# A change to a kernel

A Trainium2 kernel in raw Bass for eight cores. Each change is traced through the code before it is run; then its result is given, and at the end why.

## The inputs

From the reference program:

~~~python
D_MODEL = 1024
BATCH = 1
SEQ = 512
DEPTH = 1
FOX_HEADS = 16
FOX_HEAD_DIM = 64
FOX_WIDTH = FOX_HEADS * FOX_HEAD_DIM
Q_BLOCK = 128
FORGET_BIAS_CENTER = 3.0
GLA_HEADS = 4
GLA_KEY_DIM = D_MODEL // 2
GLA_VAL_DIM = D_MODEL
GLA_HK = GLA_KEY_DIM // GLA_HEADS
GLA_HV = GLA_VAL_DIM // GLA_HEADS
GLA_GATE_RANK = 16
GLA_GATE_NORMALIZER = 16.0
GLA_CHUNK = 64
SPLIT_SIZES = (FOX_WIDTH, FOX_WIDTH, FOX_WIDTH, FOX_HEADS,
               GLA_KEY_DIM, GLA_KEY_DIM, GLA_VAL_DIM, GLA_GATE_RANK, GLA_VAL_DIM,
               D_MODEL, D_MODEL)
IN_COLS = int(sum(SPLIT_SIZES))
SPLIT_POINTS = tuple(int(p) for p in np.cumsum(SPLIT_SIZES)[:-1])
PEER_HEADS = 8
PEER_NKEYS = 128
PEER_N_EXPERTS = PEER_NKEYS * PEER_NKEYS
PEER_QDIM = 256
PEER_HALF = PEER_QDIM // 2
PEER_TOPK = 16
PEER_TOKEN_CHUNK = 128
ALPHA = (2.0 * DEPTH) ** 0.25
BETA = (8.0 * DEPTH) ** -0.25
LN_EPS = 1e-5
RMS_EPS = 1e-6
kernel_name = 'fox_gla_peer_deepnorm_hybrid'
def setup_inputs(seed: int = 0) -> dict:
    key = jax.random.key(seed)
    ks = jax.random.split(key, 20)
    D = D_MODEL
    def nrm(k, shape, scale):
        return jax.random.normal(k, shape, jnp.float32) * scale
    x = nrm(ks[0], (BATCH, SEQ, D), 1.0)
    col_scale = (1.0, 1.0, BETA, 1.0, 1.0, 1.0, BETA, 1.0, 1.0, 1.0, 1.0)
    col_vec = jnp.concatenate([jnp.full((n,), s, jnp.float32) for n, s in zip(SPLIT_SIZES, col_scale)])
    w_in = nrm(ks[1], (DEPTH, D, IN_COLS), D ** -0.5) * col_vec
    b_fgate = FORGET_BIAS_CENTER + nrm(ks[2], (DEPTH, FOX_HEADS), 0.5)
    w_gla_g2 = nrm(ks[3], (DEPTH, GLA_GATE_RANK, GLA_KEY_DIM), GLA_GATE_RANK ** -0.5)
    b_gla_g2 = nrm(ks[4], (DEPTH, GLA_KEY_DIM), 0.1)
    gla_norm_g = 1.0 + nrm(ks[5], (DEPTH, GLA_HV), 0.05)
    w_br_fox = nrm(ks[6], (DEPTH, FOX_WIDTH, D), FOX_WIDTH ** -0.5 * BETA)
    w_br_gla = nrm(ks[7], (DEPTH, GLA_VAL_DIM, D), GLA_VAL_DIM ** -0.5 * BETA)
    w_o = nrm(ks[8], (DEPTH, D, D), D ** -0.5 * BETA)
    ln1_g = 1.0 + nrm(ks[9], (DEPTH, D), 0.05)
    ln1_b = nrm(ks[10], (DEPTH, D), 0.02)
    peer_wq = nrm(ks[11], (DEPTH, D, PEER_HEADS * PEER_QDIM), D ** -0.5)
    peer_subkeys = nrm(ks[12], (DEPTH, PEER_HEADS, 2, PEER_NKEYS, PEER_HALF), PEER_HALF ** -0.5)
    peer_u = nrm(ks[13], (DEPTH, PEER_N_EXPERTS, D), D ** -0.5)
    peer_v = nrm(ks[14], (DEPTH, PEER_N_EXPERTS, D), BETA)
    ln2_g = 1.0 + nrm(ks[15], (DEPTH, D), 0.05)
    ln2_b = nrm(ks[16], (DEPTH, D), 0.02)
    return {'x': x, 'w_in': w_in, 'b_fgate': b_fgate, 'w_gla_g2': w_gla_g2, 'b_gla_g2': b_gla_g2,
            'gla_norm_g': gla_norm_g, 'w_br_fox': w_br_fox, 'w_br_gla': w_br_gla, 'w_o': w_o,
            'ln1_g': ln1_g, 'ln1_b': ln1_b, 'peer_wq': peer_wq, 'peer_subkeys': peer_subkeys,
            'peer_u': peer_u, 'peer_v': peer_v, 'ln2_g': ln2_g, 'ln2_b': ln2_b}
def setup_inputs(seed=0):
    import zlib
    import numpy as np
    out = dict(_drawn_inputs(seed))
    spreads = {}
    factors = {'b_gla_g2': 3.095, 'gla_norm_g': 2.897, 'ln2_b': 2.86}
    for name, (base, spread) in spreads.items():
        noise = np.random.default_rng([zlib.crc32(name.encode()), seed]).standard_normal(out[name].shape)
        drawn = base * np.exp(spread * noise) if base else spread * noise
        out[name] = __import__('jax').numpy.asarray(drawn.astype(out[name].dtype))
    for name, factor in factors.items():
        out[name] = (out[name] * factor).astype(out[name].dtype)
    return out
~~~

## The kernel

This version passes the check below. Parts that the changes do not touch are left out, as marked.

~~~python
from contextlib import ExitStack
import concourse.bass as bass
from concourse import mybir
F32 = mybir.dt.float32
F32R = mybir.dt.float32r
BF16 = mybir.dt.bfloat16
U32 = mybir.dt.uint32
ALU = mybir.AluOpType
ACT = mybir.ActivationFunctionType
AX_X = mybir.AxisListType.X
CORES = 8
P = 128
D = 1024
T = 512
OWN = T // CORES
PAST = T - OWN
TB = T // P
KD = D // P
HALF = 512
COLS = 256
PIECE = KD // 2 * COLS
FOX_HEADS, FOX_DIM = 16, 64
PAIRS = FOX_HEADS // 2
GLA_HEADS, GLA_DK, GLA_DV = 4, 128, 256
SUB = 32
SUBS = OWN // SUB
GATE_NORM = 16.0
RANK = 16
PEER_HEADS, NKEYS, TOPK = 8, 128, 16
HEAD_GROUPS = PEER_HEADS // 2
PICKS = HEAD_GROUPS * TOPK
ALPHA = 2.0 ** 0.25
LN_EPS = 1e-5
RMS_EPS = 1e-6
MASKED = -1e30
LARGEST = 3.0e38
DECAY_CAP = 1e17
KB = 1024
ORDER = [(chunk[:-1], int(chunk[-1])) for chunk in """
    gk0 gk1 gq1 gq0 fk0 fq1 fq0 fq2 fq3 fv0 gog0 gog1 gog2 gog3 fk1 gv0 gv1 gv2 gv3 fv1 zg0 zg1 zf0 zf1 fk2 zg2 zg3
    bg3 bg2 fv2 zf2 zf3 fk3 bg0 bg1 fv3 bf0 bf1 bf2 bf3 wo0 wo1 wo2 wo3 wq0 wq1 wq2 wq3 wq4 wq5 wq6 wq7""".split()]
BY_KEY, BY_ROW, WHOLE = ("gk", "fk"), ("fv",), "wq"
AT = {chunk: n for n, chunk in enumerate(ORDER)}
BY_HALVES = ("bf", "wo")
def fox_head(i, e):
    return 2 * (i - i % 2) + i % 2 + 2 * e
def pieces():
    order = []
    for name, i in ORDER:
        if name not in BY_HALVES:
            order += [(name, i, 0), (name, i, 1)]
        elif i == 0:
            order += [(name, chunk, half) for half in range(2) for chunk in range(D // COLS)]
    return order
PIECE_ORDER = pieces()
PIECES = len(PIECE_ORDER)
BEHIND = {
    "gk0": "misc0", "gk1": "misc_fold0", "gq0": "pre0", "fk0": "gq_fold0", "fq0": "gla_decay0", "fq2": "x_lo0",
    "fv0": "gla_scores0 fq_fold0", "gog2": "gla_tokens0", "gog3": "scores0 scores1 exp0 exp1", "fk1": "probs0 probs1",
    "gv0": "values0 values1 scores2", "gv1": "scores3 exp2 exp3", "gv3": "gla_norm0 gates0", "fv1": "probs2 probs3",
    "zg0": "values2 values3", "fk2": "gla_turn0", "zg2": "scores4 scores5 exp4 exp5", "zg3": "gates1",
    "fv2": "probs4 probs5", "zf2": "values4 values5", "zf3": "gates2", "fk3": "scores6 scores7 exp6 exp7",
    "fv3": "probs6 probs7", "bf0": "values6 values7", "bf3": "merged_turn0 merged_turn1",
    "wo2": "wo_fold0 wo_fold1", "wo3": "wo_fold2 wo_fold3 x10", "wq1": "peer_scores0 x1_rows0",
    "wq6": "peer_scores1 peer_scores2", "wq7": "peer_scores3",
}
GLA_TURN_BEFORE = 4
EXTRAS = [[(step[:-1], int(step[-1])) for step in BEHIND.get(name + str(i), "").split()] for name, i in ORDER]
def unit_of(name, i, blk=0):
    return (name, 2 * i + blk) if name in BY_KEY + BY_ROW else (name, i if name in ("wo", "wq") else i // 2)
def units():
    begun, first, last = {}, {}, {}
    for n, (name, i, half) in enumerate(PIECE_ORDER):
        for blk in range(2):
            unit = unit_of(name, i, blk)
            begun.setdefault(unit, len(begun))
            first.setdefault(unit, n)
            last[unit] = n
    return begun, first, last
UNIT, FIRST_PIECE, LAST_PIECE = units()
DONE_ORDER = sorted(UNIT, key=lambda unit: (LAST_PIECE[unit], unit[1]))
FOLD_KINDS = ("gog", "zf", "zg", "gv")
GATE_KINDS = ("bf", "bg")
ENDING = [[unit for unit in DONE_ORDER if LAST_PIECE[unit] // 2 == n] for n in range(len(ORDER))]
RING = 4
GV_END = 2 * AT["gv", 3] + 2
def behind_step(step):
    return 2 * next(n for n, steps in enumerate(EXTRAS) if (step, 0) in steps) + 2
KEY_VALUE = [n for n, (name, _, _) in enumerate(PIECE_ORDER) if name in BY_KEY + BY_ROW]
PART_OF = {n: j for j, n in enumerate(KEY_VALUE)}
KV_END = KEY_VALUE[-1] + 1
KV_NEAR_END = KEY_VALUE[-3] + 1
SPLIT = 4
AHEAD = 3
EARLIER = {("fv", 2): 1}
SPLIT_AT = [[n for n in KEY_VALUE[2:] if max(n // 2 - AHEAD - EARLIER.get(ORDER[n // 2], 0), 0) == chunk]
            for chunk in range(len(ORDER))]
ZF_END, BG_END, SCORED = (2 * max(AT[unit] for unit in AT if unit[0] == name) + 2 for name in ("zf", "bg", "fk"))
WQ_FROM, WQ_LATE = 2 * AT["wq", 0], 2 * AT["wq", 2]
ONCE = {16: 0, 20: 1, 24: 2, 28: 3, 112: 4, 116: 5, 120: 6, 124: 7, 68: 10, 72: 11, 76: 12, 200: 13}
ROWS_END, GATE_END, TURN_END, DIFF_END = 4, 8, 13, 14
LAST_ONES = (184, 188, 192, 200, 168, 172, 160, 164, 176, 180, 40, 44)
SLOTS = [(kb, 0, "once") for kb in ONCE]
# ... lines 104 to 108 left out
SLOTS += [(84 + 4 * s, behind_step("gla_turn"), "gla_turned") for s in range(2)]
SLOTS += [(108, BG_END, "bg_used"), (184, ZF_END, "zf_used"), (200, ZF_END, "zf_folded")]
SLOTS += [(kb, SCORED, "scored") for kb in (0, 4, 8, 12, 188)]
SLOTS += [(kb, KV_NEAR_END, "kv_near_end") for kb in (152, 156, 168, 172)]
SLOTS += [(kb, KV_END, "kv_used") for kb in (160, 164, 176, 180, 40, 44)]
SLOT_KB = [kb for kb, _, _ in SLOTS]
def places():
    free = [since for _, since, _ in SLOTS]
    held = [None] * len(SLOTS)
    place, before = [], []
    for n in range(PIECES):
        if n in ONCE.values():
            s = next(s for s, (kb, _, what) in enumerate(SLOTS) if what == "once" and ONCE[kb] == n)
        else:
            def order(s):
                kb, _, what = SLOTS[s]
                kept = kb in LAST_ONES
                barred = what == "once" or (kb <= 12 and n >= WQ_FROM) or (kept and 2 * AT["bf", 0] <= n < WQ_LATE)
                return barred, n >= WQ_LATE and not kept, free[s], s
            s = min(range(len(SLOTS)), key=order)
        place.append(s)
        before.append(held[s])
        held[s] = n
        free[s] = n + 1 - (2 * AHEAD if n in PART_OF and n > 2 * AHEAD else 0)
    return place, before
PLACE, BEFORE = places()
GATHERS = [(group, k) for group in range(HEAD_GROUPS) for k in range(TOPK)]
TILES, TILES_KB, TILE_KB = 14, 64, 8
PICKED_AT = {(0, 0): 1, (0, 1): 2, (0, 8): 3, (1, 0): 4, (2, 0): 5, (3, 0): 6}
BATCHES = [(group, first, first + 4) for group in range(HEAD_GROUPS) for first in range(0, TOPK, 4)]
APART = len(GATHERS) - 4
MOST = 4
ROUTED_FIRST = 2
ROUTE_BEFORE = {1: 2, 3: 3}
START_WARMING, WARMING = 4, 3
X1_BANK = (7, 5)
WO_BANK = (6, 7, 4, 5)
class Steps:
    def __init__(self, eng, sem):
        self.eng, self.sem, self.total = eng, sem, 0
    def did(self, instruction):
        instruction.then_inc(self.sem, 1)
        self.total += 1
        return self.total
    def then(self, instruction):
        self.did(instruction)
        self.eng.wait_ge(self.sem, self.total)
def decoder_layer(nc, xT, x_rows, x_own, key_bias, w_pieces, w_small, b_fgate, w_g2, b_g2, gla_g, ln1_cols, subkeys,
                  uv_tab, ln2_g, ln2_b, out):
    c8 = nc.dram_tensor("c8_scratch", (FOX_HEADS, T), F32).ap()
    uv_rows = uv_tab.rearrange("e (h d) -> (e h) d", h=2)
    with ExitStack() as ctx:
        ctx.enter_context(nc.allow_non_contiguous_dma(reason="small parameter loads"))
        def sem(name):
            return ctx.enter_context(nc.semaphore(name))
        origin = (nc.sbuf_base + 31) // 32 * 32
        def at(name, shape, dt, kb):
            size = 2 if dt == BF16 else 4
            for n in shape[1:]:
                size *= n
            start = origin + int(kb * KB)
            assert start + size <= 229344, (name, start + size)
            return nc.alloc_sbuf_tensor_at(name, shape, dt, offset=start)
        XRAW = at("xT_raw", [P, KD, T], F32, 0)
        FK = at("fox_kT", [P, PAIRS, T], F32, 0)
        RRAW = at("x_rows_raw", [P, TB, D], F32, 16)
        FV = at("fox_v", [P, TB, D], F32, 16)
        XH = at("xT_hi", [P, KD, T], F32R, 32)
        XL = at("xT_lo", [P, KD, T], F32R, 48)
        RH = at("x_rows_hi", [P, TB, D], F32R, 64)
        RL = at("x_rows_lo", [P, TB, D], F32R, 80)
        pr = [at(f"probs{b}", [P, T], F32, 64 + 2 * b) for b in range(2)]
        PT = [at(f"probsT{b}", [P, TB, P], F32, 68 + 2 * b) for b in range(2)]
        FS = at("foxT", [P, PAIRS, OWN], F32, 72)
        ZF = at("fox_gate", [P, D], F32, 76)
        ZG = at("gla_gate", [P, D], F32, 80)
        OG = at("out_gate", [OWN, D], F32, 84)
        GO = at("gla_rows", [OWN, D], F32, 88)
        BR = at("fox_rows_gated", [P, D], F32, 92)
        GK = at("gla_kT", [P, GLA_HEADS, T], F32, 96)
        BS = at("decay_sum", [P, GLA_HEADS, T], F32, 104)
        MG = at("gla_rows_gated", [P, D], F32, 96)
        WR = at("w_o_rows", [P, D], F32, 100)
        gn_row = at("gla_norm_rows", [OWN, GLA_DV], F32, 92)
        squares = at("gla_squares", [OWN, D], F32, 104)
        GS = at("glaT", [P, KD, OWN], F32, 108)
# ... lines 195 to 197 left out
        AXS = at("gla_tokens", [P, GLA_HEADS, KD, OWN], F32, 112)
        raw = [at(f"piece_raw{s}", [P, PIECE], F32, kb) for s, kb in enumerate(SLOT_KB)]
        hi = [at(f"piece_hi{s}", [P, PIECE], F32R, 152 + 4 * s) for s in range(SPLIT)]
        lo = [at(f"piece_lo{s}", [P, PIECE], F32R, 152 + 4 * (SPLIT + s)) for s in range(SPLIT)]
        XS = at("x_ownT", [P, KD, OWN], F32, 184)
        BQ = at("fox_qT", [P, PAIRS, OWN], F32, 188)
        QR = at("q_rows", [P, D], F32, 192)
        GQR = at("gla_q_rows", [P, HALF], F32, 192)
# ... lines 206 to 214 left out
        ATH = at("gla_scores_hi", [P, TB, COLS], F32R, 96)
        ATL = at("gla_scores_lo", [P, TB, COLS], F32R, 100)
        cb = [at(f"c_rows{b}", [P, T], F32, 196 + 2 * b) for b in range(2)]
        ones = at("ones", [P, T], F32, 196)
        QT = at("q_tilde", [P, GLA_HEADS, OWN], F32, 200)
        QI = at("q_inter", [P, GLA_HEADS, OWN], F32, 201)
        KO = at("k_own", [P, SUBS, GLA_HEADS, OWN], F32, 202)
        fold_tmp = [at(f"fold_lo{b}", [OWN, HALF], F32, 200 + 2 * b) for b in range(2)]
        ident = at("ident", [P, P], F32, 204)
        FF = at("fold", [P, P], F32, 204.5)
# ... lines 225 to 241 left out
        MS = at("mergedT", [P, KD, OWN], F32, 32)
        XN = at("x_own_rows", [P, D], F32, 36)
# ... lines 244 to 249 left out
        XA = at("x1_scaled", [P, HALF], F32, 36)
        Y = at("y", [P, HALF], F32, 38)
        stats2 = at("ln2_stats", [P, 2, 6], F32, 56)
        sk = at("subkeysT", [P, 2 * PEER_HEADS, NKEYS], F32, 24)
        PQ = [at(f"peer_q_rows{b}", [P, HALF], F32, 8 + 2 * b) for b in range(2)]
# ... lines 255 to 278 left out
        PS = [ctx.enter_context(nc.psum_tensor(f"bank{b}", [P, HALF], F32)) for b in range(8)]
# ... lines 280 to 290 left out
        S = {name: sem(name) for name in names}
# ... lines 292 to 298 left out
        FOLD = {unit: n for n, unit in enumerate(u for u in DONE_ORDER if u[0] in FOLD_KINDS)}
        COPIED = {unit: n for n, unit in enumerate(u for u in DONE_ORDER if u[0] not in FOLD_KINDS + GATE_KINDS + BY_ROW)}
        GATED = {unit: n for n, unit in enumerate(u for u in DONE_ORDER if u[0] in GATE_KINDS)}
        def loaded(eng, n):
            earlier = [m for m in range(n) if PLACE[m] == PLACE[n]]
            eng.wait_ge(raw_loaded[PLACE[n]], 16 * (loads_before[PLACE[n]] + len(earlier) + 1))
        def gathered(eng, n):
            eng.wait_ge(tile_loaded[n % TILES], 16 * (n // TILES + 1))
        def gathered_v(eng, n):
            if n >= APART:
                eng.wait_ge(v_loaded[n - APART], 16)
            else:
                gathered(eng, n)
        def wait_unit(eng, unit):
            eng.wait_ge(S["piece_used"], LAST_PIECE[unit] + 1)
            return PS[UNIT[unit] % RING]
        def wait_read(eng, unit):
            name, i = unit
            if name in FOLD_KINDS:
                eng.wait_ge(S["fold_done"], FOLD[unit] + 1)
            elif name in GATE_KINDS:
                eng.wait_ge(S["m_made"], GATED[unit] + 1)
            elif name in BY_ROW:
                eng.wait_ge(S["fv_made"], i + 1)
            else:
                eng.wait_ge(S["copied"], COPIED[unit] + 1)
        block = ctx.enter_context(nc.Block())
        @block.sync
        def _(sp):
            def after(n):
                if n == 2 * AT["fv", 0] + 1:
                    sp.wait_ge(S["lo_made"], ROWS_END)
                    sp.dma_start(RRAW[:, :, :], x_rows.rearrange("(b p) d -> p b d", p=P)).then_inc(S["rows_loaded"], 16)
                if n == 2 * AT["wq", 1] + 1:
                    sp.wait_ge(S["piece_used"], KV_END)
                    sp.wait_ge(S["pv_full"], PAIRS)
                    sp.dma_start(sk[:, :, :], subkeys).then_inc(S["sk_loaded"], 16)
                    for dst, src in ((XN[0:OWN, :], x_own), (XN[OWN:P, :], x_own), (ln_cols[:, :, :], ln1_cols)):
                        sp.dma_start(dst, src).then_inc(S["late_loaded"], 16)
                if n == PIECES - 1:
                    sp.wait_ge(S["piece_used"], max(m for m in range(PIECES) if SLOT_KB[PLACE[m]] in (0, 4)) + 1)
                    for j, src in enumerate((ln2_g, ln2_b)):
                        sp.dma_start(ln2_rows[:, j, :], src).then_inc(S["ln2_loaded"], 16)
            def load_x(part):
                k = slice(2 * part, 2 * part + 2)
                sp.dma_start(XRAW[:, k, :], xT.rearrange("(k p) t -> p k t", p=P)[:, k, :]).then_inc(x_loaded[part], 16)
            for n in range(PIECES):
                if n == 0:
# ... lines 347 to 358 left out
                if before in PART_OF:
                    sp.wait_ge(S["lo_made"], PART_OF[before] + 1)
                elif before is not None:
                    sp.wait_ge(S["piece_used"], before + 1)
                elif SLOTS[PLACE[n]][2] == "decay":
                    sp.wait_ge(S["decay_made"], 2 * GLA_HEADS)
# ... lines 365 to 370 left out
                elif SLOTS[PLACE[n]][2] == "gv_used":
                    sp.wait_ge(S["piece_used"], GV_END)
                elif SLOTS[PLACE[n]][2] == "bg_used":
                    sp.wait_ge(S["piece_used"], BG_END)
                elif SLOTS[PLACE[n]][2] == "zf_used":
                    sp.wait_ge(S["piece_used"], ZF_END)
                elif SLOTS[PLACE[n]][2] == "zf_folded":
                    sp.wait_ge(S["fold_done"], len(FOLD))
                elif SLOTS[PLACE[n]][2] == "scored":
                    sp.wait_ge(S["s_full"], PAIRS)
                elif SLOTS[PLACE[n]][2] == "kv_near_end":
                    sp.wait_ge(S["piece_used"], KV_NEAR_END)
                elif SLOTS[PLACE[n]][2] == "kv_used":
                    sp.wait_ge(S["piece_used"], KV_END)
                sp.dma_start(raw[PLACE[n]][:, :], w_pieces[n, :, :]).then_inc(raw_loaded[PLACE[n]], 16)
                after(n)
            sp.wait_ge(S["y_made"], 1)
            sp.dma_start(out[:, 0:HALF], Y[0:OWN, :]).then_inc(S["y_stored"], 16)
            sp.wait_ge(S["y_stored"], 32)
        CONSTS = 10 + 1 + 3 + 2 + 3
        ONE_MADE = 7
        @block.gpsimd
        def _(pool):
            made = Steps(pool, S["consts_made"])
            made.did(pool.memset(ident[:, :], 0.0))
            made.did(pool.memset(FF[:, :], 0.0))
            made.did(pool.memset(fold_bf[:, :], 0.0))
            made.did(pool.memset(mask_bf[:, :], 0.0))
            made.did(pool.memset(maskT[:, :], 1.0))
            made.did(pool.memset(ones[:, :], 1.0))
            made.did(pool.memset(one_col[:, :], 1.0))
            made.did(pool.memset(eps_col[:, :], LN_EPS))
            made.did(pool.memset(BS[:, :, OWN:OWN + 1], 0.0))
            made.then(pool.memset(ff_sum[:, OWN:OWN + 1], 0.0))
            def diagonal(m, base, cols):
                return pool.affine_select(out=m[:, :], in_=m[:, :], compare_op=ALU.not_equal, fill=1.0, base=base,
                                          pattern=[[-1, cols]], channel_multiplier=1)
            made.did(diagonal(ident, 0, P))
            for base in (0, OWN, -OWN):
                made.then(diagonal(FF, base, P))
            for base in (0, OWN):
                made.then(diagonal(fold_bf, base, P))
            made.did(pool.affine_select(out=mask_bf[:, :], in_=mask_bf[:, :], compare_op=ALU.is_ge, fill=MASKED,
                                        base=0, pattern=[[-1, OWN]], channel_multiplier=1))
            made.did(pool.affine_select(out=maskT[0:OWN, :], in_=maskT[0:OWN, :], compare_op=ALU.is_ge, fill=0.0,
                                        base=0, pattern=[[1, OWN]], channel_multiplier=-1))
            made.did(pool.iota(iota[:, :], pattern=[[1, TOPK]], base=0, channel_multiplier=0,
                               allow_small_or_imprecise_dtypes=True))
            assert made.total == CONSTS
            for n, (g, k) in enumerate(GATHERS):
                if n < TILES:
                    start = TILES_KB + TILE_KB * n
                    here = [s for s, kb in enumerate(SLOT_KB) if start <= kb < start + TILE_KB]
                    last = max([m for m in range(PIECES) if PLACE[m] in here] + [KV_END])
                    pool.wait_ge(S["piece_used"], last + 1)
                else:
                    pool.wait_ge(S["v_used"], n - TILES + 1)
                if (g, k) in PICKED_AT:
                    pool.wait_ge(S["idx_made"], PICKED_AT[g, k])
                place = expert[:, g * TOPK + k:g * TOPK + k + 1]
                if n < APART:
                    pool.indirect_dma_start(out=tiles[n % TILES][:, :], out_offset=None, in_=uv_tab,
                                            in_offset=bass.IndirectOffsetOnAxis(ap=place, axis=0)
                                            ).then_inc(tile_loaded[n % TILES], 16)
                else:
                    pool.indirect_dma_start(out=tiles[n % TILES][:, 0:D], out_offset=None, in_=uv_rows,
                                            in_offset=bass.IndirectOffsetOnAxis(ap=row_of[:, 0, n - APART:n - APART + 1], axis=0)
                                            ).then_inc(tile_loaded[n % TILES], 16)
            for n in range(APART, len(GATHERS)):
                pool.indirect_dma_start(out=tiles[n % TILES][:, D:], out_offset=None, in_=uv_rows,
                                        in_offset=bass.IndirectOffsetOnAxis(ap=row_of[:, 1, n - APART:n - APART + 1], axis=0)
                                        ).then_inc(v_loaded[n - APART], 16)
        @block.scalar
        def _(act):
            steps = Steps(act, S["act_step"])
            def round_piece(n):
                loaded(act, n)
                j = PART_OF[n]
                if j >= SPLIT:
                    act.wait_ge(S["piece_used"], KEY_VALUE[j - SPLIT] + 1)
                act.activation(hi[j % SPLIT][:, :], raw[PLACE[n]][:, :], ACT.Copy).then_inc(S["hi_made"], 1)
            act.wait_ge(S["consts_made"], ONE_MADE)
            act.activation(spare[:, :], one_col[:, :], ACT.Copy)
            for k in range(KD):
                act.wait_ge(x_loaded[k // 2], 16)
                act.activation(XH[:, k, :], XRAW[:, k, :], ACT.Copy).then_inc(S["xh_made"], 1)
                if k == 1:
                    round_piece(0)
# ... lines 459 to 463 left out
            def load_c(u):
                for e in range(2):
                    act.dma_start(cb[u % 2][e * OWN:(e + 1) * OWN, :], c8[fox_head(u, e):fox_head(u, e) + 1, :].to_broadcast([OWN, T])
                                  ).then_inc(cb_loaded[u % 2], 16)
            def evacuate(name, i):
                if name in GATE_KINDS + BY_ROW:
                    return
                bank = wait_unit(act, (name, i))
                if name == "gk":
                    act.activation(GK[:, i, :], bank[:, :], ACT.Copy).then_inc(S["copied"], 1)
                elif name == "fk":
                    act.wait_ge(S["misc_full"], 1)
                    act.activation(FK[:, i, :], bank[:, :], ACT.Copy).then_inc(S["copied"], 1)
                elif name == "gq":
                    act.activation(GQR[:, :], bank[:, :], ACT.Copy).then_inc(S["copied"], 1)
                elif name == "fq":
                    if i == 0:
                        act.wait_ge(S["gq_full"], 1)
                    act.activation(QR[:, i * HALF:(i + 1) * HALF], bank[:, :], ACT.Copy).then_inc(S["copied"], 1)
                elif name == "wo":
                    act.activation(WR[:, i * COLS:(i + 1) * COLS], bank[:, 0:COLS], ACT.Copy).then_inc(S["copied"], 1)
                elif name == "wq":
                    g, e = i // 2, i % 2
                    if g >= 2:
                        act.wait_ge(S["qt_full"], g - 1)
                    act.activation(PQ[g % 2][:, e * COLS:(e + 1) * COLS], bank[:, 0:COLS], ACT.Copy).then_inc(S["copied"], 1)
                elif name in FOLD_KINDS:
                    f = FOLD[name, i]
# ... lines 492 to 613 left out
            def behind(chunk):
                for unit in ENDING[chunk]:
                    evacuate(*unit)
                for e in EXTRAS[chunk]:
                    extra(*e)
# ... lines 619 to 622 left out
            def gate_exp(g):
                act.wait_ge(S["best_made"], g + 1)
                act.activation(gate[:, g, :], gate[:, g, :], ACT.Exp, accum_out=gsum[:, g:g + 1]
                               ).then_inc(S["gate_exp"], 1)
# ... lines 627 to 631 left out
            for b, (g, first, end) in enumerate(BATCHES):
# ... lines 633 to 635 left out
                act.activation(coef[:, g, first:end], dots[:, g, first:end], ACT.Gelu).then_inc(S["gelu_made"], 1)
            act.wait_ge(S["gelu_made"], len(BATCHES))
            act.activation(spare[:, :], one_col[:, :], ACT.Sqrt)
            act.wait_ge(S["half_stats"], 1)
# ... lines 640 to 642 left out
            act.wait_ge(S["y_made"], 1)
            act.dma_start(out[:, HALF:D], Y[OWN:P, :]).then_inc(S["y_stored"], 16)
        @block.tensor
        def _(pe):
            BY_NUMBER = {n: unit for unit, n in UNIT.items()}
            def unit_bank(unit, piece):
                n = UNIT[unit]
                if n >= RING and FIRST_PIECE[unit] == piece:
                    wait_read(pe, BY_NUMBER[n - RING])
                return PS[n % RING]
            def by_key(n, name, i, half):
                s = PART_OF[n] % SPLIT
                for blk in range(2):
                    bank = unit_bank((name, 2 * i + blk), n)
                    for kk in range(4):
                        k, c = 4 * half + kk, slice(kk * COLS + blk * P, kk * COLS + (blk + 1) * P)
                        for part, (w, x) in enumerate(((hi, XH), (hi, XL), (lo, XH))):
                            mm = pe.matmul(bank[:, :], w[s][:, c], x[:, k, :], start=(k == 0 and part == 0),
                                           stop=(k == KD - 1 and part == 2))
                mm.then_inc(S["piece_used"], 1)
            def first_keys(n, name, i, half):
                s = PART_OF[n] % SPLIT
                pe.wait_ge(S["hi_made"], n + 1)
                for kk in range(4):
                    k = 4 * half + kk
                    for part, (w, x, made) in enumerate(((hi, XH, "xh_made"), (hi, XL, "xl_made"), (lo, XH, None))):
# ... lines 669 to 672 left out
                        for blk in range(2):
                            bank = unit_bank((name, 2 * i + blk), n)
                            mm = pe.matmul(bank[:, :], w[s][:, kk * COLS + blk * P:kk * COLS + (blk + 1) * P], x[:, k, :],
                                           start=(k == 0 and part == 0), stop=(k == KD - 1 and part == 2))
                mm.then_inc(S["piece_used"], 1)
            def by_row(name, i):
                for pair in range(2):
                    bank = unit_bank((name, 2 * i + pair), 2 * AT[name, i])
                    for t2 in range(2):
                        last = pair == 1 and t2 == 1
                        t = slice((2 * pair + t2) * P, (2 * pair + t2 + 1) * P)
                        for k in range(KD):
                            s = PART_OF[2 * AT[name, i] + k // 4] % SPLIT
                            c = slice(k % 4 * COLS, (k % 4 + 1) * COLS)
                            for part, (w, x) in enumerate(((hi, XH), (hi, XL), (lo, XH))):
                                mm = pe.matmul(bank[:, t2 * COLS:(t2 + 1) * COLS], x[:, k, t], w[s][:, c],
                                               start=(k == 0 and part == 0), stop=(k == KD - 1 and part == 2))
                            if last and k % 4 == 3:
                                mm.then_inc(S["piece_used"], 1)
            OPERAND = {"gq": XS, "fq": XS, "gog": XS, "zf": XS, "zg": XS, "bf": FS, "bg": GS, "wo": MS}
            def own(n, name, i, half):
                unit = unit_of(name, i)
                place = 0 if name == "wo" else i % 2 * COLS
                bank = unit_bank(unit, n)
                begins = half == 0 and (name != "bf" or FIRST_PIECE[unit] == n)
                for kk in range(4):
                    k, c = 4 * half + kk, slice(kk * COLS, (kk + 1) * COLS)
                    e = k % 2
                    stand = AXS[:, i, k, :] if name == "gv" else OPERAND[name][:, k, :]
                    mm = pe.matmul(bank[e * OWN:(e + 1) * OWN, place:place + COLS], stand, raw[PLACE[n]][:, c],
                                   start=begins and kk < 2, stop=k >= KD - 2, skip_group_check=name == "bf")
                mm.then_inc(S["piece_used"], 1)
            def own_whole(n, name, i, half):
                bank = unit_bank((name, i), n)
                for kk in range(4):
                    k, c = 4 * half + kk, slice(kk * COLS, (kk + 1) * COLS)
                    e = k % 2
                    if i == 0:
                        if k < KD // 2:
                            pe.wait_ge(S["x1t_act"], k + 1)
                        else:
                            pe.wait_ge(S["x1t_dve"], k - KD // 2 + 1)
                    mm = pe.matmul(bank[e * OWN:(e + 1) * OWN, 0:COLS], X1T[:, k, :],
                                   raw[PLACE[n]][:, c], start=k < 2, stop=k >= KD - 2)
                mm.then_inc(S["piece_used"], 1)
            def halves(bank, place, stand, moving, start=True, stop=True, skip_group_check=False):
                for e in range(2):
                    r = slice(e * OWN, (e + 1) * OWN)
                    mm = pe.matmul(bank[r, place:place + moving.shape[-1]], stand[:, r], moving, start=start, stop=stop,
                                   skip_group_check=skip_group_check)
                return mm
            def turn_queries(i, e):
                wait_read(pe, ("wq", 2 * i + e))
                for ea in (2 * e, 2 * e + 1):
                    mm = halves(PS[6 + i % 2], ea * OWN, PQ[i % 2][:, ea * P:(ea + 1) * P], FF[:, 0:OWN])
                return mm
            READY = {"gq": ("xs_made", 1), "gv": ("ax_made", TB), "bf": ("fox_made", PAIRS // 2), "bg": ("gs_made", 1)}
            def extra(name, i):
# ... lines 731 to 789 left out
                elif name == "scores":
                    if i % 2:
                        return
                    for pair in (i, i + 1):
                        wait_read(pe, ("fk", pair))
                    pe.wait_ge(S["ax_made"], TB)
                    pe.wait_ge(S["bq_made"], 1)
                    if i >= 2:
# ... lines 798 to 814 left out
                    mm.then_inc(S["t_full"], 1)
                elif name == "values":
                    pe.wait_ge(S["pt_made"], i + 1)
                    pe.wait_ge(S["fv_made"], 2 * (i // 2 + 1))
                    for kb in range(TB):
                        for e in range(2):
                            r, head = slice(e * OWN, (e + 1) * OWN), fox_head(i, e)
# ... lines 822 to 838 left out
                elif name == "wo_fold":
                    wait_read(pe, ("wo", i))
                    halves(PS[WO_BANK[i]], 0, FF[:, :], WR[:, i * COLS:(i + 1) * COLS]).then_inc(S["wo_full"], 1)
                elif name == "x1":
                    for _ in range(WARMING):
# ... lines 844 to 881 left out
            for n in range(PIECES):
# ... lines 883 to 885 left out
                elif n >= 2:
                    pe.wait_ge(S["lo_made"], PART_OF[n] + 1)
                if name == "wo" and i == 0:
                    pe.wait_ge(S["ms_made"], half + 1)
# ... lines 890 to 895 left out
                elif name in BY_KEY:
                    by_key(n, name, i, half)
                elif name in BY_ROW:
                    if half == 0:
                        continue
                    by_row(name, i)
                elif name == WHOLE:
                    own_whole(n, name, i, half)
                    if (i, half) == (1, 0):
# ... lines 905 to 932 left out
        def _(dve):
            steps = Steps(dve, S["dve_step"])
            def rest(n):
                j = PART_OF[n]
                dve.wait_ge(S["hi_made"], j + 1)
                dve.tensor_tensor(lo[j % SPLIT][:, :], raw[PLACE[n]][:, :], hi[j % SPLIT][:, :].bitcast(F32), ALU.subtract
                                  ).then_inc(S["lo_made"], 1)
# ... lines 940 to 948 left out
            def add_parts(unit, dst, scale=1.0):
                f = FOLD[unit]
                bank = wait_unit(dve, unit)
                dve.wait_ge(S["fold_lo"], f + 1)
                dve.scalar_tensor_tensor(out=dst, in0=bank[0:OWN, :], scalar=scale, in1=fold_tmp[f % 2][:, :], op0=ALU.mult,
                                         op1=ALU.add).then_inc(S["fold_done"], 1)
                dve.wait_ge(S["fold_done"], f + 1)
            def evacuate(name, i):
                c = slice(i * HALF, (i + 1) * HALF)
                if name == "fv":
                    bank = wait_unit(dve, (name, i))
                    chunk, pair = i // 2, i % 2
                    dve.tensor_copy(FV[:, 2 * pair:2 * pair + 2, chunk * COLS:(chunk + 1) * COLS],
                                    bank[:, :].rearrange("p (t c) -> p t c", t=2)).then_inc(S["fv_made"], 1)
                elif name in ("gog", "zf", "zg"):
                    if FOLD[name, i] == 0:
                        dve.wait_ge(S["ax_full"], TB)
                    add_parts((name, i), {"gog": OG, "zf": ZF, "zg": ZG}[name][0:OWN, c])
                elif name == "gv":
                    add_parts((name, i), GO[:, c], GLA_DK ** -0.5)
                elif name in GATE_KINDS:
                    bank = wait_unit(dve, (name, i))
                    dve.wait_ge(S["gates_ready"], {"bg": 2, "bf": 3}[name])
                    rows, z = {"bg": (MG, ZG), "bf": (BR, ZF)}[name]
                    dve.tensor_tensor(rows[:, c], bank[:, :], z[:, c], ALU.mult).then_inc(S["m_made"], 1)
            def extra(name, i):
                if name == "misc_fold":
# ... lines 976 to 1103 left out
            def aggregate(parts, var_sem):
                dve.wait_ge(S["dve_step"], steps.total)
                dve.bn_aggr(mv[:, :], parts[:, :, :].rearrange("p a s -> p (a s)")).then_inc(S[var_sem], 1)
            def invert(std_sem):
                dve.wait_ge(S[std_sem], 1)
                steps.then(dve.reciprocal(rstd[:, :], rstd[:, :]))
# ... lines 1110 to 1113 left out
                def done(step):
                    dve.wait_ge(S["dve_step"], step)
# ... lines 1116 to 1145 left out
                def pair(wide):
                    shape = [P, wide, wide]
                    return steps.did(dve.tensor_tensor(
                        cand[:, 0:wide, 0:wide] if wide == TOPK else cand8[:, :, :],
                        top_v[:, 0, 0:wide].unsqueeze(2).to_broadcast(shape),
                        top_v[:, 1, 0:wide].unsqueeze(1).to_broadcast(shape), ALU.add))
# ... lines 1152 to 1195 left out
            def behind(chunk):
                name, i = ORDER[chunk]
                if (name, i) == ("fv", 0):
                    dve.wait_ge(S["rl_made"], TB)
                for unit in ENDING[chunk]:
                    evacuate(*unit)
                for e in EXTRAS[chunk]:
                    extra(*e)
# ... lines 1204 to 1207 left out
            def normalise(g):
                dve.wait_ge(S["gate_exp"], g + 1)
                steps.then(dve.reciprocal(gsum[:, g:g + 1], gsum[:, g:g + 1]))
                dve.tensor_scalar(gate[:, g, :], gate[:, g, :], gsum[:, g:g + 1], None, ALU.mult).then_inc(S["gate_made"], 1)
# ... lines 1212 to 1237 left out
            for b in range(len(BATCHES)):
# ... lines 1239 to 1241 left out
                weigh(b)
            dve.wait_ge(S["v_used"], len(GATHERS))
            dve.bn_stats(stats2[:, 0, :], PS[0][:, :]).then_inc(S["half_stats"], 1)
            dve.wait_ge(S["half_stats"], 1)
# ... lines 1246 to 1255 left out
def kernel(**inputs):
# ... lines 1257 to 1259 left out
    def arr(name):
        return np.asarray(inputs[name])[0]
# ... lines 1262 to 1265 left out
    fq, fk, fv, ff, gq, gk, gv, gg1, gog, zf, zg = (w_in[:, cuts[k]:cuts[k + 1]] for k in range(len(sizes)))
    wq = arr("peer_wq").reshape(D, 2, HEAD_GROUPS, COLS).transpose(0, 2, 1, 3).reshape(D, PEER_HEADS * COLS)
    weights = {"fq": fq, "fk": fk, "fv": fv, "gq": gq, "gk": gk, "gv": gv, "gog": gog, "zf": zf, "zg": zg,
               "bf": arr("w_br_fox"), "bg": arr("w_br_gla"), "wo": arr("w_o"), "wq": wq}
    pieces = [weights[name][half * HALF:(half + 1) * HALF, i * COLS:(i + 1) * COLS].reshape(4, P, COLS).transpose(1, 0, 2)
              .reshape(P, PIECE) for name, i, half in PIECE_ORDER]
    shared = {
        "w_pieces": np.stack(pieces),
        "w_small": np.concatenate([ff, gg1, ff, gg1], axis=1).reshape(KD, P, OWN).transpose(1, 0, 2),
# ... lines 1275 to 1297 left out
    args = [nc.dram_tensor(f"in_{name}", a.shape, mybir.dt.from_np(a.dtype), kind="ExternalInput").ap()
            for name, a in per_core[0].items()]
    out = nc.dram_tensor("out_0", (OWN, D), F32, kind="ExternalOutput").ap()
# ... lines 1301 to 1304 left out
~~~

## The check

Each version is built for the chip and then run in the instruction-level simulator with its race detector on. The run must end, and the outputs must be finite and agree with the reference within bounds. A version can fail by a data race, a semaphore race, a deadlock, NaN or inf, wrong values, a read of memory that it has not written, or a refusal by the build. The simulator fills memory that was never written with NaN and refuses most reads of bytes that still belong to an earlier tile. The race detector takes semaphore waits and drains, with what follows from them, as order. Queue order serves between TensorE's matmuls and transposes, except in the row-tile case below; on another engine it does not order a compute instruction's write after an earlier compute instruction's read, whatever the distance. It also counts as data races, when nothing orders them, two engines on one PSUM bank and 32-partition quadrant, reads included; two matmuls from different row tiles of one tiling mode into one bank and quadrant; and two Pool instructions in which different Q7 cores both read or both write the same 16 partitions, the cores being counted from each operand's start partition. A wait on an engine's compute instruction covers its earlier compute instructions. Most reads of SBUF or PSUM bytes last written under another tensor's name are refused, padding included.

## Change 1, to the kernel above

~~~diff
--- before.py
+++ after.py
@@ -37,8 +37,8 @@
 DECAY_CAP = 1e17
 KB = 1024
 ORDER = [(chunk[:-1], int(chunk[-1])) for chunk in """
-    gk0 gk1 gq1 gq0 fk0 fq1 fq0 fq2 fq3 fv0 gog0 gog1 gog2 gog3 fk1 gv0 gv1 gv2 gv3 fv1 zg0 zg1 zf0 zf1 fk2 zg2 zg3
-    bg3 bg2 fv2 zf2 zf3 fk3 bg0 bg1 fv3 bf0 bf1 bf2 bf3 wo0 wo1 wo2 wo3 wq0 wq1 wq2 wq3 wq4 wq5 wq6 wq7""".split()]
+    gk0 gk1 gq1 gq0 fk0 fq1 fq0 fq2 fq3 fk1 gog0 gog1 gog2 gog3 gv0 gv1 fv0 fv1 gv2 gv3 zg0 zg1 fk2 zg2 zg3 bg3 bg2
+    fk3 bg0 bg1 zf0 zf1 fv2 fv3 zf2 zf3 bf0 bf1 bf2 bf3 wo0 wo1 wo2 wo3 wq0 wq1 wq2 wq3 wq4 wq5 wq6 wq7""".split()]
 BY_KEY, BY_ROW, WHOLE = ("gk", "fk"), ("fv",), "wq"
 AT = {chunk: n for n, chunk in enumerate(ORDER)}
 BY_HALVES = ("bf", "wo")
@@ -56,11 +56,11 @@
 PIECES = len(PIECE_ORDER)
 BEHIND = {
     "gk0": "misc0", "gk1": "misc_fold0", "gq0": "pre0", "fk0": "gq_fold0", "fq0": "gla_decay0", "fq2": "x_lo0",
-    "fv0": "gla_scores0 fq_fold0", "gog2": "gla_tokens0", "gog3": "scores0 scores1 exp0 exp1", "fk1": "probs0 probs1",
-    "gv0": "values0 values1 scores2", "gv1": "scores3 exp2 exp3", "gv3": "gla_norm0 gates0", "fv1": "probs2 probs3",
-    "zg0": "values2 values3", "fk2": "gla_turn0", "zg2": "scores4 scores5 exp4 exp5", "zg3": "gates1",
-    "fv2": "probs4 probs5", "zf2": "values4 values5", "zf3": "gates2", "fk3": "scores6 scores7 exp6 exp7",
-    "fv3": "probs6 probs7", "bf0": "values6 values7", "bf3": "merged_turn0 merged_turn1",
+    "fk1": "gla_scores0 fq_fold0", "gog2": "gla_tokens0", "gog3": "scores0 scores1 exp0 exp1",
+    "gv1": "probs0 probs1 scores2 scores3 exp2 exp3", "fv1": "values0 values1 probs2 probs3", "gv2": "values2 values3",
+    "gv3": "gla_norm0 gates0", "zg1": "gla_turn0", "fk2": "scores4 scores5 exp4 exp5", "zg3": "gates1",
+    "bg3": "probs4 probs5", "fk3": "scores6 scores7 exp6 exp7", "fv3": "values4 values5 probs6 probs7",
+    "zf2": "values6 values7", "zf3": "gates2", "bf3": "merged_turn0 merged_turn1",
     "wo2": "wo_fold0 wo_fold1", "wo3": "wo_fold2 wo_fold3 x10", "wq1": "peer_scores0 x1_rows0",
     "wq6": "peer_scores1 peer_scores2", "wq7": "peer_scores3",
 }
@@ -75,7 +75,7 @@
             unit = unit_of(name, i, blk)
             begun.setdefault(unit, len(begun))
             first.setdefault(unit, n)
-            last[unit] = n
+            last[unit] = n if name not in BY_ROW else 2 * AT[name, i] + blk
     return begun, first, last
 UNIT, FIRST_PIECE, LAST_PIECE = units()
 DONE_ORDER = sorted(UNIT, key=lambda unit: (LAST_PIECE[unit], unit[1]))
@@ -89,12 +89,16 @@
 KEY_VALUE = [n for n, (name, _, _) in enumerate(PIECE_ORDER) if name in BY_KEY + BY_ROW]
 PART_OF = {n: j for j, n in enumerate(KEY_VALUE)}
 KV_END = KEY_VALUE[-1] + 1
-KV_NEAR_END = KEY_VALUE[-3] + 1
 SPLIT = 4
 AHEAD = 3
-EARLIER = {("fv", 2): 1}
-SPLIT_AT = [[n for n in KEY_VALUE[2:] if max(n // 2 - AHEAD - EARLIER.get(ORDER[n // 2], 0), 0) == chunk]
-            for chunk in range(len(ORDER))]
+def parts_used(n):
+    name, i, _ = PIECE_ORDER[n]
+    return 2 * AT[name, i - i % 2] + 4 if name in BY_ROW else n + 1
+def split_at(n):
+    j = PART_OF[n]
+    freed = parts_used(KEY_VALUE[j - SPLIT]) if j >= SPLIT else 0
+    return max(n // 2 - AHEAD, (freed + 1) // 2 - 1, 0)
+SPLIT_AT = [[n for n in KEY_VALUE[2:] if split_at(n) == chunk] for chunk in range(len(ORDER))]
 ZF_END, BG_END, SCORED = (2 * max(AT[unit] for unit in AT if unit[0] == name) + 2 for name in ("zf", "bg", "fk"))
 WQ_FROM, WQ_LATE = 2 * AT["wq", 0], 2 * AT["wq", 2]
 ONCE = {16: 0, 20: 1, 24: 2, 28: 3, 112: 4, 116: 5, 120: 6, 124: 7, 68: 10, 72: 11, 76: 12, 200: 13}
@@ -109,8 +113,7 @@
 SLOTS += [(84 + 4 * s, behind_step("gla_turn"), "gla_turned") for s in range(2)]
 SLOTS += [(108, BG_END, "bg_used"), (184, ZF_END, "zf_used"), (200, ZF_END, "zf_folded")]
 SLOTS += [(kb, SCORED, "scored") for kb in (0, 4, 8, 12, 188)]
-SLOTS += [(kb, KV_NEAR_END, "kv_near_end") for kb in (152, 156, 168, 172)]
-SLOTS += [(kb, KV_END, "kv_used") for kb in (160, 164, 176, 180, 40, 44)]
+SLOTS += [(kb, KV_END, "kv_used") for kb in (152, 156, 168, 172, 160, 164, 176, 180, 40, 44)]
 SLOT_KB = [kb for kb, _, _ in SLOTS]
 def places():
     free = [since for _, since, _ in SLOTS]
@@ -326,7 +329,7 @@
         @block.sync
         def _(sp):
             def after(n):
-                if n == 2 * AT["fv", 0] + 1:
+                if n == 2 * AT["fk", 1] + 1:
                     sp.wait_ge(S["lo_made"], ROWS_END)
                     sp.dma_start(RRAW[:, :, :], x_rows.rearrange("(b p) d -> p b d", p=P)).then_inc(S["rows_loaded"], 16)
                 if n == 2 * AT["wq", 1] + 1:
@@ -378,8 +381,6 @@
                     sp.wait_ge(S["fold_done"], len(FOLD))
                 elif SLOTS[PLACE[n]][2] == "scored":
                     sp.wait_ge(S["s_full"], PAIRS)
-                elif SLOTS[PLACE[n]][2] == "kv_near_end":
-                    sp.wait_ge(S["piece_used"], KV_NEAR_END)
                 elif SLOTS[PLACE[n]][2] == "kv_used":
                     sp.wait_ge(S["piece_used"], KV_END)
                 sp.dma_start(raw[PLACE[n]][:, :], w_pieces[n, :, :]).then_inc(raw_loaded[PLACE[n]], 16)
@@ -447,7 +448,7 @@
                 loaded(act, n)
                 j = PART_OF[n]
                 if j >= SPLIT:
-                    act.wait_ge(S["piece_used"], KEY_VALUE[j - SPLIT] + 1)
+                    act.wait_ge(S["piece_used"], parts_used(KEY_VALUE[j - SPLIT]))
                 act.activation(hi[j % SPLIT][:, :], raw[PLACE[n]][:, :], ACT.Copy).then_inc(S["hi_made"], 1)
             act.wait_ge(S["consts_made"], ONE_MADE)
             act.activation(spare[:, :], one_col[:, :], ACT.Copy)
@@ -675,20 +676,17 @@
                             mm = pe.matmul(bank[:, :], w[s][:, kk * COLS + blk * P:kk * COLS + (blk + 1) * P], x[:, k, :],
                                            start=(k == 0 and part == 0), stop=(k == KD - 1 and part == 2))
                 mm.then_inc(S["piece_used"], 1)
-            def by_row(name, i):
-                for pair in range(2):
-                    bank = unit_bank((name, 2 * i + pair), 2 * AT[name, i])
-                    for t2 in range(2):
-                        last = pair == 1 and t2 == 1
-                        t = slice((2 * pair + t2) * P, (2 * pair + t2 + 1) * P)
-                        for k in range(KD):
-                            s = PART_OF[2 * AT[name, i] + k // 4] % SPLIT
-                            c = slice(k % 4 * COLS, (k % 4 + 1) * COLS)
-                            for part, (w, x) in enumerate(((hi, XH), (hi, XL), (lo, XH))):
-                                mm = pe.matmul(bank[:, t2 * COLS:(t2 + 1) * COLS], x[:, k, t], w[s][:, c],
-                                               start=(k == 0 and part == 0), stop=(k == KD - 1 and part == 2))
-                            if last and k % 4 == 3:
-                                mm.then_inc(S["piece_used"], 1)
+            def by_row(name, wide):
+                first = 2 * AT[name, 2 * wide]
+                for b in range(TB):
+                    bank = unit_bank((name, TB * wide + b), FIRST_PIECE[name, TB * wide + b])
+                    for k in range(KD):
+                        s = PART_OF[first + k // 2] % SPLIT
+                        c = slice(k % 2 * HALF, (k % 2 + 1) * HALF)
+                        for part, (w, x) in enumerate(((hi, XH), (hi, XL), (lo, XH))):
+                            mm = pe.matmul(bank[:, :], x[:, k, b * P:(b + 1) * P], w[s][:, c], start=(k == 0 and part == 0),
+                                           stop=(k == KD - 1 and part == 2))
+                    mm.then_inc(S["piece_used"], 1)
             OPERAND = {"gq": XS, "fq": XS, "gog": XS, "zf": XS, "zg": XS, "bf": FS, "bg": GS, "wo": MS}
             def own(n, name, i, half):
                 unit = unit_of(name, i)
@@ -815,7 +813,7 @@
                     mm.then_inc(S["t_full"], 1)
                 elif name == "values":
                     pe.wait_ge(S["pt_made"], i + 1)
-                    pe.wait_ge(S["fv_made"], 2 * (i // 2 + 1))
+                    pe.wait_ge(S["fv_made"], TB * (i // 4 + 1))
                     for kb in range(TB):
                         for e in range(2):
                             r, head = slice(e * OWN, (e + 1) * OWN), fox_head(i, e)
@@ -896,9 +894,9 @@
                 elif name in BY_KEY:
                     by_key(n, name, i, half)
                 elif name in BY_ROW:
-                    if half == 0:
+                    if (i % 2, half) != (1, 1):
                         continue
-                    by_row(name, i)
+                    by_row(name, i // 2)
                 elif name == WHOLE:
                     own_whole(n, name, i, half)
                     if (i, half) == (1, 0):
@@ -957,9 +955,8 @@
                 c = slice(i * HALF, (i + 1) * HALF)
                 if name == "fv":
                     bank = wait_unit(dve, (name, i))
-                    chunk, pair = i // 2, i % 2
-                    dve.tensor_copy(FV[:, 2 * pair:2 * pair + 2, chunk * COLS:(chunk + 1) * COLS],
-                                    bank[:, :].rearrange("p (t c) -> p t c", t=2)).then_inc(S["fv_made"], 1)
+                    wide, b = i // TB, i % TB
+                    dve.tensor_copy(FV[:, b, wide * HALF:(wide + 1) * HALF], bank[:, :]).then_inc(S["fv_made"], 1)
                 elif name in ("gog", "zf", "zg"):
                     if FOLD[name, i] == 0:
                         dve.wait_ge(S["ax_full"], TB)
@@ -1267,8 +1264,15 @@
     wq = arr("peer_wq").reshape(D, 2, HEAD_GROUPS, COLS).transpose(0, 2, 1, 3).reshape(D, PEER_HEADS * COLS)
     weights = {"fq": fq, "fk": fk, "fv": fv, "gq": gq, "gk": gk, "gv": gv, "gog": gog, "zf": zf, "zg": zg,
                "bf": arr("w_br_fox"), "bg": arr("w_br_gla"), "wo": arr("w_o"), "wq": wq}
-    pieces = [weights[name][half * HALF:(half + 1) * HALF, i * COLS:(i + 1) * COLS].reshape(4, P, COLS).transpose(1, 0, 2)
-              .reshape(P, PIECE) for name, i, half in PIECE_ORDER]
+    def piece(name, i, half):
+        w = weights[name]
+        if name in BY_ROW:
+            k, c = (i % 2 * 2 + half) * 2 * P, i // 2 * HALF
+            w = w[k:k + 2 * P, c:c + HALF].reshape(2, P, HALF)
+        else:
+            w = w[half * HALF:(half + 1) * HALF, i * COLS:(i + 1) * COLS].reshape(4, P, COLS)
+        return w.transpose(1, 0, 2).reshape(P, PIECE)
+    pieces = [piece(*part) for part in PIECE_ORDER]
     shared = {
         "w_pieces": np.stack(pieces),
         "w_small": np.concatenate([ff, gg1, ff, gg1], axis=1).reshape(KD, P, OWN).transpose(1, 0, 2),
~~~

### Trace

1. The diff, hunk by hunk.
- `ORDER`: fk1 moves to chunk 9, fv0 and fv1 become chunks 16 and 17, fv2 and fv3 chunks 32 and 33, zf0/zf1 30/31, zf2/zf3 34/35.
- `BEHIND`: the attention steps are re-hung. scores2 and exp2 now precede values0, and scores6 and exp6 precede values4.
- `units()`: the last piece of a row unit becomes `2 * AT[name, i] + blk`.
- `parts_used`, `split_at`, `SPLIT_AT`: timing of the hi and lo parts (152 to 184 KB).
- `kv_near_end`: four slots move to `kv_used`.
- SP: the `RRAW` load follows piece `2 * AT["fk", 1] + 1`.
- ACT: `round_piece` waits `parts_used(...)`.
- PE: `by_row` takes four pieces, one bank per token block. `values` waits `TB * (i // 4 + 1)`.
- DVE: the fv copy goes to `FV[:, b, wide * HALF:...]`.
- Host: fv pieces hold two 128-row blocks of 512 columns.

2. Layout of the new pieces. Host: `k = (i % 2 * 2 + half) * 2 * P`. This gives rows 0 for (fv0,0), 256 for (fv0,1), 512 for (fv1,0) and 768 for (fv1,1). PE: `PART_OF[first + k // 2]`, columns `k % 2 * HALF`. k=0 reads piece 32 at 0, k=3 reads piece 33 at 512, k=7 reads piece 35 at 512, which is row 896. A piece is 2*512 = 1024 = `PIECE` columns. fv2 starts at column `2 // 2 * 512` = 512, matching `wide` = 1. Multiplied operands agree.

3. Does `piece_used` still mean what its waiters take it to mean? Pieces 0 to 31 bring it to 32. At 32, 33 and 34 the loop continues. At 35 `(i % 2, half) == (1, 1)` runs `by_row("fv", 0)`, which increments once per b: 33, 34, 35, 36. `LAST_PIECE` of units 0 to 3 is 32, 33, 34, 35, so `wait_unit` waits 33 to 36, one per finished bank. The second group, at piece 67, goes 65 to 68, and `KV_END` is 68. The counts close.

4. Ring banks. Numbers in order of beginning: gk 0-3, gq 4, fk 5-6, fq 7-8, fk 9-10, gog 11-12, gv0 13, fv 14-17, gv1 18, zg0 19, fk 20-21, zg1 22, bg1 23, fk 24-25, bg0 26, zf0 27, fv 28-31, zf1 32. `by_row` passes `FIRST_PIECE[...]` itself, so the test in `unit_bank` always waits. Unit 14 waits (fk,3) copied, 15 gog0, 16 gog1, 17 gv0 with `fold_done` 3. DVE folds gv0 in chunk 15, before it waits on fv. For units 28 to 31 the predecessors are fk6, fk7, bg0 (`m_made` 2, chunk 29) and zf0 (chunk 31). All are evacuated before DVE reaches chunk 32. One full-bank group per bank has `start` only at k=0, part 0, so no other group's written bits are cleared.

5. Can the parts deadlock? `KEY_VALUE` is 0,1,2,3,8,9,18,19,32,33,34,35,44,45,54,55,64,65,66,67. `split_at(32)` is max(13, 4) = 13; 34 gives max(14, 9) = 14; 44 gives max(19, (36+1)//2-1 = 17) = 19; 54 gives 24; 64 gives max(29, 22) = 29; 66 gives max(30, 27) = 30. Pieces 32 to 35 are thus split at chunks 13 and 14, before DVE's fv copies in chunk 16, which need PE at piece 35. The opposite order would have been a cycle; these numbers exclude it.

6. Are hi and lo buffers overwritten early? Parts 8 to 11 take slots 0 to 3. j=12 waits `parts_used(32)` = 2*16+4 = 36, after all four fv banks, since every bank reads every part. j=16 waits 45, j=18 waits 55. lo is written after `hi_made` j+1, which follows that same ACT wait, so lo is covered. PE waits `lo_made` 12 at piece 35 before `by_row`.

7. FV. `dve.wait_ge(S["rl_made"], TB)` still precedes fv0's copy, now at chunk 16, so `RRAW` at 16 KB is finished with. The `RRAW` load waits `lo_made` 4 and is issued after piece 19, the same piece number as earlier, so slots 16 to 28 are free. The copy reads [128,512] of PSUM as F32 into SBUF: legal. Unit i gives `wide, b = i // 4, i % 4`, all 128 partitions of token block b.

8. Values. `fox_head(3, 1)` = 2*2+1+2 = 7, ending at column 512, so i = 0..3 need only wide 0, and `fv_made` 4 suffices. `fox_head(4, 0)` = 8 needs wide 1, and i=4 waits 8. values0 stands at chunk 17, where DVE has already evacuated fv units 0 to 3 in chunks 16 and 17. values4 stands at chunk 33, after units 4 to 7. No cycle.

9. Does exp2 before values0 destroy anything? `pr` has two buffers, and probs0 and probs1 still precede exp2. `PT` has two, and values0 and values1 precede probs2 in the fv1 list; likewise values4 and values5 precede probs6. `FS` has dimensions on partitions and queries along columns, so a per-query sum would be applied to the rows before they are turned. That suggests the sums are used in exp, before probs turns the rows. The wait after `if i >= 2:` and the banks of scores and values lie in omitted lines and are not guessed.

10. Fold and gate order. FOLD is now gog0, gog1, gv0, gv1, zg0, zg1, zf0, zf1, and both engines take it from `DONE_ORDER`, so `fold_tmp[f % 2]` agrees. gates1 ends at chunk 24 before bg at 26. gates2 is at 35 before bf is evacuated at 37 or later. gla_turn at chunk 21 precedes bg's `gs_made` at 25. gv at 14 follows gla_tokens at 12. bf wants `fox_made` 4 at 36, after values6 and values7 at 34.

11. Scores: scores2 (chunk 15) reads fk units 2 and 3, copied at 9. scores4 at 22 and scores6 at 27 follow the evacuation of their own units in the same chunk's `behind`. Closed by `for unit in ENDING[chunk]` before the extras.

12. Raw slots. gla_turned opens at 44, scored at 56, bg_used at 60, kv_used at 68, zf at 72. The scored wait is met after chunk 27, which needs pieces up to 55. Part of `SLOTS` is left out, so the placement cannot be fully run. Several opening points moved earlier than in the former order (50, 66, 70, 72), gv_used moved from 38 to 40, the four `kv_near_end` slots from 66 to 68 and zf from 64 to 72, so scarcity looks unlikely. Reuse of an fv slot waits `lo_made` (12 at most for the first group), produced at chunk 14 while PE still has chunks 14 and 15 ready. Slots at 152 to 180 wait 68, the last reading of hi and lo. `XS` at 184 waits 72, after zf3.

13. Forecast. No printed line yields a fault. The riskiest new access is the four-part hold of hi and lo through `by_row`, closed by `act.wait_ge(S["piece_used"], parts_used(KEY_VALUE[j - SPLIT]))`. The remaining doubt is the omitted slot lines and the bank waits of scores against values. A pass is expected.

Verdict before the run: it passes the check (chance of passing: 77 in 100).

### Result

The version passed the check. It also gave the right result on a Trainium2 chip.

## Why change 1 passed

A near version deadlocked:

~~~text
DeadlockException: Deadlock detected!
simulate(): machine quiescent with 9 timeline(s) still parked — deadlock:
  Core 0: ACT waits for DVE, DVE waits for SP, SP waits for ACT.
  Core 0: ACT is stuck at I-865 (Activation, kernel.py:534): at0_made (Sem138) is 0 and must be >= 1. DVE I-3015 (TensorTensor, kernel.py:1039) would add 1, but comes 9 instructions after I-3001, where DVE is stuck.
  Core 0: DVE is stuck at I-3001 (EventSemaphore, just before kernel.py:1007): rows_loaded (Sem103) is 0 and must be >= 16. SP I-293 (DMACopy, kernel.py:334) would add 16, but comes 6 instructions after I-281, where SP is stuck.
[cut]
~~~

From that version to this one:

~~~diff
--- before.py
+++ after.py
@@ -330,5 +330,5 @@
         def _(sp):
             def after(n):
-                if n == 2 * AT["fv", 0] + 1:
+                if n == 2 * AT["fk", 1] + 1:
                     sp.wait_ge(S["lo_made"], ROWS_END)
                     sp.dma_start(RRAW[:, :, :], x_rows.rearrange("(b p) d -> p b d", p=P)).then_inc(S["rows_loaded"], 16)
~~~

The easiest place to break was the load of `RRAW`. SP issues it in line with the weight pieces, and `if n == 2 * AT["fk", 1] + 1:` puts it after piece 2*9+1 = 19, the same piece at which fv0, then chunk 9, triggered it before. `gla_scores0` kept its place too: it moved from behind fv0 to behind fk1, both chunk 9.

The near version kept `AT["fv", 0]`, now 16, so the load would come after piece 33, with later pieces' slot waits in front of it. The message gives the cycle. SP is parked at I-281, six instructions before the load I-293 that adds `rows_loaded`, and waits for ACT. DVE is parked at I-3001 on `rows_loaded`, nine instructions before I-3015, which adds `at0_made`. ACT is parked at I-865 on `at0_made`. Likely DVE's wait belongs to `x_lo0`, behind fq2, and ACT's to `gla_scores0`, behind chunk 9; their bodies, and the wait on which SP stands, are left out.

The rule comes from code and message: SP's stream is in order, so a load behind a blocked slot wait never starts. The early load is also safe for its memory. `sp.wait_ge(S["lo_made"], ROWS_END)` waits for 4, when the pieces 0 to 3 at 16 to 28 KB have been split.

The trace in hindsight. The forecast was right. Step 7 came nearest: it recounted that the load follows piece 19 as before, and closed the reuse of the memory with `lo_made` 4. It did not ask which engine waits on `rows_loaded`, or what stands before the load in SP's queue; that was the risk the near version shows. Step 5 traced a different possible cycle, and its chunk numbers 13, 14, 19, 24, 29 and 30 recount. Step 9 rested partly on a guess about omitted probs and bank lines, and step 12 on an incomplete slot list ("scarcity looks unlikely"). The simulator pass and the right result on the chip settle both doubts for this version.

To carry over. When chunks are reordered and a side load is keyed to one chunk's position in an in-order DMA queue, compute its new trigger piece and check that it still comes before every slot wait that depends on what the engines waiting for that load do after that wait.
